# A change to a kernel

A Trainium2 kernel in raw Bass. Each change is traced through the code before it is run; then its result is given, and at the end why.

## The inputs

From the reference program:

~~~python
D_MODEL = 1024
BATCH = 1
SEQ = 256
DEPTH = 2
N_MIXERS = 4
Q_BLOCK = 128
GATHER_CHUNK = 16
MAX_POS_OFFSET = 4096
MLA_HEADS = 8
MLA_NOPE = 128
MLA_ROPE = 64
MLA_V = 128
MLA_Q_RANK = 256
MLA_KV_RANK = 256
ROPE_BASE = 10000.0
MOBA_HEADS = 8
MOBA_HD = 128
MOBA_BLOCK = 256
MOBA_TOPK = 3
NSA_HEADS = 8
NSA_GROUPS = 2
NSA_HD = 128
NSA_CMP_LEN = 32
NSA_CMP_STRIDE = 16
NSA_SEL_BLOCK = 64
NSA_SEL_TOPN = 16
NSA_WINDOW = 512
NSA_FORCE_BONUS = 100.0
SB_HEADS = 8
SB_HD = 128
D_FF = 2816
CONV_W = 3
LN_EPS = 1e-5
RMS_EPS = 1e-6
NEG = -1e30
TINY = 1e-30
DEEPNORM_ALPHA = (2 * DEPTH) ** 0.25
DEEPNORM_BETA = (8 * DEPTH) ** -0.25
HEAD_DIM = 64
A_Q_HEADS = 8
A_KV_HEADS = 2
A_GROUP = A_Q_HEADS // A_KV_HEADS
WINDOW = 128
BLOCK = 128
B_HEADS = 8
A_WIDTH = A_Q_HEADS * HEAD_DIM
A_KV_WIDTH = A_KV_HEADS * HEAD_DIM
B_WIDTH = B_HEADS * HEAD_DIM
ATTN_WIDTH = A_WIDTH + B_WIDTH
ATTN_IN = sum(ATTN_SPLITS)
REL_BUCKETS = 32
REL_MAX_EXACT = 16
REL_MAX_DIST = 128
LRU_BLOCKS = 8
def setup_inputs(seed=0):
    out = dict(first_inputs(seed))
    for name, value in second_inputs(seed + 1).items():
        if name != "x":
            out[name + "_2"] = value
    return out
def setup_inputs(seed=0):
    import zlib
    import numpy as np
    out = dict(_drawn_inputs(seed))
    spreads = {}
    factors = {'ffn_conv_b': 8.0,
     'mla_q_norm': 8.0,
     'mla_kv_norm': 8.0,
     'rel_bias_2': 8.0,
     'norm_g_2': 7.186,
     'ada_b_2': 3.603,
     'attn_sinks_2': 64.0,
     'attn_b_f_2': 4.105,
     'lru_conv_b_2': 6.17,
     'lru_w_a_2': 3.219,
     'lru_b_a_2': 64.0,
     'lru_b_x_2': 33.728}
    for name, (base, spread) in spreads.items():
        noise = np.random.default_rng([zlib.crc32(name.encode()), seed]).standard_normal(out[name].shape)
        drawn = base * np.exp(spread * noise) if base else spread * noise
        out[name] = __import__('jax').numpy.asarray(drawn.astype(out[name].dtype))
    for name, factor in factors.items():
        out[name] = (out[name] * factor).astype(out[name].dtype)
    return out
~~~

## The kernel

This version passes the check below. Parts that the changes do not touch are left out, as marked.

~~~python
from contextlib import ExitStack
import numpy as np
import concourse.bass as bass
from concourse import mybir
P = 128
D = 1024
KT = D // P
S = 256
QB = S // P
DFF = 2816
FT = DFF // P
FI = FT // 2
HEADS = 8
NOPE, ROPE, VD = 128, 64, 128
MLA_RANK = 256
HD2 = 64
CONV2 = 4
BUCKETS, EXACT, MAXDIST = 32, 16, 128
ALPHA = 4.0 ** 0.25
LN_EPS, RMS_EPS = 1e-5, 1e-6
NEG = -1e30
CAUSAL = P + S
# ... lines 23 to 30 left out
AX = mybir.AxisListType
# ... lines 32 to 34 left out
RAW = 3
UNITS = 6
UL = 1024
AHEAD = UNITS - 1
MODRAW = 2
SD = 3
SKEW = 8
TAIL = 3
C_ID, C_SWAP32, C_SWAP64, C_DUP, C_DUPS = (i * P for i in range(5))
C_MASK = 5 * P
C_COL = C_MASK + CAUSAL
C_SELF, C_SEL1 = C_COL + 6, C_COL + 14
C_BUCKET = C_COL + 22
C_END = C_BUCKET + 2 * S
PB = [
    [("c", 8), ("c_2", 8), ("q_norm", 2), ("kv_norm", 2), ("norm_g", 16), ("final_g", 8), ("conv2_w", 32),
     ("conv2_b", 8), ("b_a", 8), ("b_x", 8), ("lam", 8)],
    [("mod_b", 96)],
    [("ada_b", 48), ("ln_g", 32), ("ln_b", 32)],
    [("conv_w0", 66), ("conv_b0", 22)],
# ... lines 55 to 87 left out
def weight_stream(w):
    out = []
    def cols(key, src, n0, n=256, copies=1):
        out.append((key, [(src[:, n0:n0 + n].rearrange("(k p) c -> p k c", p=P), i * n) for i in range(copies)],
                    n * copies))
# ... lines 93 to 95 left out
    def ffn(i):
        for it in range(FI + 1):
            if it < FI:
                cols(("ffa", i, it), w["ffn_w_in"][i], it * 256)
                cols(("ffb", i, it), w["ffn_w_in"][i], DFF + it * 256)
            if it:
# ... lines 102 to 110 stand in the diff
            if name == "uq":
                src = src.rearrange("(k p) (h c) -> p k h c", p=P, h=4)
                out.append(((name, j), [(src[:, k:k + 1, :, a:b], at) for k in range(2)
                                        for a, b, at in ((0, NOPE, 0), (NOPE, NOPE + ROPE, 4 * NOPE))], width))
# ... lines 115 to 119 left out
        for part in range(3):
# ... lines 121 to 148 left out
def modulation_stream(w):
    mod, ada = w["mod_w"], w["ada_w_2"]
    out = []
    def rows(g, parts):
        for k in range(KT):
            out.append((g, k, [(src[k * P:(k + 1) * P, a:b], at) for src, a, b, at in parts]))
    groups = [
        [(mod[0], 0, 2048, 0)], [(mod[0], 2048, 4096, 0)], [(mod[0], 4096, 5120, 0)], [(mod[0], 5120, 6144, 0)],
        [(mod[1], 0, 2048, 0)], [(mod[1], 2048, 4096, 0)], [(mod[1], 4096, 6144, 0)],
        [(ada[0], 0, 2048, 0)],
        [(ada[0], 2048, 3072, 0)],
# ... lines 160 to 184 stand in the diff
        if n in early:
            mod_landed.append(16)
        else:
            count[mod_slot[n]] += 16 * len(parts)
            mod_landed.append(count[mod_slot[n]])
    with ExitStack() as ctx:
        def sb(name, shape, dt=F32):
            return ctx.enter_context(nc.sbuf_tensor(name, shape, dt))
        sems = {}
        def sem(name):
            if name not in sems:
                sems[name] = ctx.enter_context(nc.semaphore(name))
            return sems[name]
        raw = sb("raw", [P, RAW, 2 * UL])
        modraw = sb("modraw", [P, MODRAW, 2048])
        w_hi = sb("w_hi", [P, UNITS, UL], F32R)
        w_lo = sb("w_lo", [P, UNITS, UL], F32R)
        h_hi = sb("h_hi", [P, KT * S], F32R)
        h_lo = sb("h_lo", [P, KT * S], F32R)
# ... lines 204 to 207 left out
        modsum = sb("modsum", [P, 2048])
        qz = sb("qz", [P, KT * S])
        kk = sb("kk", [P, 12 * S])
        vv = sb("vv", [P, 2 * 12 * P])
        of = sb("of", [P, KT * S])
        bias = sb("bias", [P, 8 * S])
        prob = sb("prob", [P, SD * CAUSAL])
        probT = sb("probT", [P, 2 * CAUSAL])
        cst = sb("cst", [P, C_BUCKET])
        cols = sb("cols", [P, 5 * P])
        modc = sb("modc", [P, NG * 16])
        lncol = sb("lncol", [P, 12 * KT])
        nstat = sb("nstat", [P, 2 * 24])
        ones = sb("ones", [P, P])
        stat = sb("stat", [P, SD * 12])
        sinks = sb("sinks", [P, 8])
        small = sb("small", [P, 96])
        bf = sb("bf", [16, 1])
        rstd = sb("rstd", [P, 2 * S])
        relb = sb("relb", [BUCKETS + 1, 8])
        posq_i = sb("posq_i", [P, 2], I32)
        ebias = nc.dram_tensor("ebias", [8, SKEW, CAUSAL], F32, kind="Internal").ap()
        bank = [ctx.enter_context(nc.psum_tensor(f"bank{i}", [P, 512], F32)) for i in range(8)]
        def tiles(t, a, b):
            return t[:, a * S:b * S]
# ... lines 233 to 238 left out
        def const(at, n=1):
# ... lines 240 to 242 left out
        prow = kk[:, 0:5 * P]
        cos, sin, pos, angle = (tiles(bias, i, i + 1) for i in (0, 1, 6, 7))
        dist = bias[:, 2 * S:2 * S + CAUSAL]
        turns = bias[:, 4 * S:5 * S]
        pos_i = vv[:, 2048:2048 + S].bitcast(I32)
        alibi = [vv[:, (t * 12 + 8) * P:(t * 12 + 8) * P + CAUSAL] for t in range(2)]
        mask = const(C_MASK, CAUSAL)
        ident = const(C_ID, P)
        half = [const(C_COL + 2), const(C_COL + 3)]
        hf = kk[:, 4 * S:12 * S]
        conv = kk[:, 8 * S:12 * S]
# ... lines 254 to 260 stand in the diff
        def xrows(t, h=None):
            return x[:, t * D:(t + 1) * D] if h is None else x[:, t * D + 512 * h:t * D + 512 * h + 512]
        def qrows(t, h):
            return qz[:, t * D + 512 * h:t * D + 512 * h + 512]
# ... lines 265 to 272 left out
        N_DUMMY, N_EPS = 20, 21
        turn_index = {n: i for i, n in enumerate(sorted((0, 1, 2, 4, 5)))}
        def nst(t, a, n=1):
            return nstat[:, 24 * t + a:24 * t + a + n]
# ... lines 277 to 285 left out
        pcol = {}
        for b, rows in enumerate(PB):
            at = b * P
            for name, n in rows:
                pcol[name] = cols[:, at:at + n]
                at += n
        c_act = small[:, 0:16]
# ... lines 293 to 310 stand in the diff
        turn_keys += [(n, m) for n in ("a_q", "b_q", "b_k", "b_v") for m in range(2)]
        turn_keys += [(n, m) for n in ("a_gate", "xr", "l_gate") for m in range(4)]
        turn_banks = [0, 1, 2, 3, 0, 1, 2, 3, 7, 4, 5, 6] + [0, 1, 2, 3, 4, 5, 6, 7, 4, 5] + [6, 7, 4, 5]
# ... lines 314 to 323 left out
        }
        gate_raw = [None, tiles(qz, 0, 2), tiles(qz, 2, 4), tiles(kk, 0, 2)]
# ... lines 326 to 370 stand in the diff
                    sp.dma_start(out[0, t * P:(t + 1) * P, 512 * h:512 * h + 512], qrows(t, h)).then_inc(
                        sem("stored"), 16)
            sp.wait_ge(sem("stored"), 64)
        N_PARAM = sum(len(rows) for rows in PB) - 2
        @block.gpsimd
        def _(pool):
            pool.memset(ones[:, :], 1.0).then_inc(sem("ones"), 1)
# ... lines 378 to 392 stand in the diff
            modulation(KT, 4 * KT)
            pool.wait_ge(sem("dist_ready"), 2)
# ... lines 395 to 409 left out
            pool.memset(vv[:, :], 0.0).then_inc(sem("vv_zero"), 1)
# ... lines 411 to 413 left out
            for a in range(0, P, SKEW):
                src = bass.AP(ebias.tensor, P - 1 - a, [[CAUSAL - 1, SKEW], [SKEW * CAUSAL, 8], [1, S]])
                pool.dma_start(grid(bias[a:a + SKEW, :], 8), src).then_inc(sem("bias_in"), 16)
# ... lines 417 to 425 left out
        def _(pe):
            fold_n = [0]
            def start_unit(u):
                pe.wait_ge(sem("w_hi_ready"), u + 1)
                pe.wait_ge(sem("w_lo_ready"), u + 1)
            def feature_product(dst, u, cut, a_hi, a_lo, first, last):
                pe.matmul(dst, cut(hi(u)), a_hi, start=first, stop=False, skip_group_check=True)
                pe.matmul(dst, cut(hi(u)), a_lo, start=False, stop=False, skip_group_check=True)
                return pe.matmul(dst, cut(lo(u)), a_hi, start=False, stop=last, skip_group_check=True)
# ... lines 435 to 438 left out
            def columns_unit(key, i, dst, a, width=256, e=None):
                u = unit0(*key) + i
                step = min(width, P)
                start_unit(u)
                for k in range(4):
                    kt = 4 * i + k
                    if e is not None:
                        pe.wait_ge(sem("h_ready"), 8 * e + kt + 1)
# ... lines 447 to 451 left out
                ins.then_inc(sem("w_used"), 1)
            def columns_chunk(key, dst, a, width=256, e=None):
                for i in range(2):
                    columns_unit(key, i, dst, a, width, e)
# ... lines 456 to 464 left out
                ins.then_inc(sem("w_used"), 1)
# ... lines 466 to 478 left out
            def fold(g, b, parts=range(4)):
                pe.wait_ge(sem("mod_summed"), mod_end[g])
                for part in parts[:mod_width[g] // (4 * P)]:
                    n = fold_n[0]
                    if n >= len(b):
                        pe.wait_ge(sem("fold_summed"), n - len(b) + 1)
                    if part in row_parts.get(g, ()):
                        ins = pe.matmul(bank[b[n % len(b)]][:, :], ones[:, :], modacc[g][:, part * 512:part * 512 + 512],
                                        start=True, stop=True)
                    else:
                        for i in range(4):
                            at = (4 * part + i) * P
                            ins = pe.transpose(bank[b[n % len(b)]][:, i * P:(i + 1) * P], modacc[g][:, at:at + P], ident)
                    ins.then_inc(sem("fold_turned"), 1)
                    fold_n[0] += 1
# ... lines 494 to 500 left out
                pe.wait_ge(sem("fold_summed"), fold_n[0])
# ... lines 502 to 588 left out
                ins.then_inc(sem("w_used"), 1)
# ... lines 590 to 602 left out
                            ins.then_inc(sem("w_used"), 1)
                    ins.then_inc(sem("w_used" if (t, h) == BLOCKS[-1] else "acc_done"), 1)
            def ffn(l):
                for i in range(FI + 1):
# ... lines 607 to 621 left out
                    if i:
                        u0 = unit0("ffo", l, i - 1)
                        pe.wait_ge(sem("ff_g_ready"), n)
                        slot = lambda u: 2 * ((n - 1) % 2) + u - u0
                        if i < FI:
                            for u in (u0, u0 + 1):
# ... lines 628 to 631 left out
                                if not deferred:
                                    ins.then_inc(sem("w_used"), 1)
                        else:
# ... lines 635 to 641 left out
                            row_block(unit0("ffo", l, FI - 2) + 1, (o_hi, o_lo), held, 1, 1, False, False).then_inc(sem("w_used"), 1)
                            row_block(u0, (o_hi, o_lo), slot(u0), 1, 1, False, False).then_inc(sem("w_used"), 1)
                            row_block(u0 + 1, (o_hi, o_lo), slot(u0 + 1), 1, 1, False, True).then_inc(sem("w_used"), 1)
# ... lines 645 to 653 stand in the diff
                ins = pe.transpose(bank[b // 4][:, (b % 4) * P:(b % 4) * P + n], prow[0:n, b * P:(b + 1) * P],
                                   cst[0:n, C_ID:C_ID + n])
            ins.then_inc(sem("params_turned"), 1)
            pe.wait_ge(sem("x_in"), 16)
            for m in range(KT):
                for t in range(2):
                    at = (m % 2) * S + t * P
# ... lines 661 to 679 stand in the diff
                for m in range(2):
# ... lines 681 to 686 stand in the diff
                ins = pe.matmul(bank[4][:, i * S:(i + 1) * S], cst[0:64, at:at + P], tiles(kk, 4, 5)[0:64, :],
                                start=True, stop=True)
            ins.then_inc(sem("kr_spread"), 1)
            pe.wait_ge(sem("c_ready"), 2)
            def uq(j):
# ... lines 692 to 694 left out
                for u in (u0, u0 + 1):
                    start_unit(u)
                    kt = u - u0
# ... lines 698 to 706 left out
                    ins.then_inc(sem("w_used"), 1)
# ... lines 708 to 735 left out
                ins.then_inc(sem("w_used"), 1)
# ... lines 737 to 766 left out
                    pe.wait_ge(sem("fold_summed"), fold_n[0])
# ... lines 768 to 786 left out
                    pe.wait_ge(sem("fold_summed"), fold_n[0])
# ... lines 788 to 820 left out
            pe.wait_ge(sem("fold_summed"), fold_n[0])
# ... lines 822 to 847 left out
                    pe.wait_ge(sem("fold_summed"), fold_n[0])
# ... lines 849 to 866 left out
                    ins.then_inc(sem("w_used"), 1)
# ... lines 868 to 886 left out
        def _(act):
            nxt = [0]
            def ahead(u):
                while nxt[0] <= min(u, NU - 1):
                    v = nxt[0]
                    act.wait_ge(sem(f"w_in{v // 2 % RAW}_{v % 2}"), landed[v // 2])
                    if v >= UNITS:
                        act.wait_ge(sem("w_used"), v - UNITS + 1)
                    act.activation(hi(v), raw_unit(v), ACT.Copy).then_inc(sem("w_hi_ready"), 1)
                    nxt[0] += 1
            def product(*key):
                u = unit0(*key) + 1
                ahead(u + AHEAD)
                act.wait_ge(sem("w_used"), u + 1)
            def h_high(e, m, src):
                act.activation(tiles(h_hi, m, m + 1), tiles(src, m, m + 1), ACT.Identity,
                               bias=lncol[:, 16 * e + 8 + m:16 * e + 9 + m],
                               scale=lncol[:, 16 * e + m:16 * e + m + 1]).then_inc(sem("h_hi_ready"), 1)
# ... lines 905 to 944 left out
                act.wait_ge(sem("coefs"), e + 1)
# ... lines 946 to 999 left out
            def attention(kind, pair, beside=lambda t: None):
# ... lines 1001 to 1003 left out
                for t in range(-1, HEADS + 2):
# ... lines 1005 to 1013 left out
                    if t + 1 < HEADS:
# ... lines 1015 to 1022 left out
                        if kind == "swa":
                            act.activation(st[:, 8:10], st[:, 2:4], ACT.Exp,
                                           bias=sinks[:, t + 1:t + 2]).then_inc(sem("sink_ready"), 1)
# ... lines 1026 to 1028 left out
                    if t >= 2:
# ... lines 1030 to 1034 left out
                        elif h % 2:
                            act.wait_ge(sem("head_out"), h0 + h + 1)
                            n = h // 2 + (4 if kind == "fgt" else 0)
                            act.activation(tiles(of, n, n + 1), bank[3][:, 0:S], ACT.Copy).then_inc(
                                sem("pair_read"), 1)
                    if t + 1 < HEADS:
# ... lines 1041 to 1044 left out
                        act.activation(p[:, 0:P], p[:, 0:P], ACT.Copy, scale=st[:, 6:7]).then_inc(
                            sem("prob_part"), 1)
                        act.activation(p[:, P:CAUSAL], p[:, P:CAUSAL], ACT.Copy, scale=st[:, 7:8]).then_inc(
                            sem("prob_ready"), 1)
            def ffn(l):
                w2, cb = pcol[f"conv_w{l}"], pcol[f"conv_b{l}"]
                for i in range(FI):
                    n = l * FI + i
                    if l == 1 and i == FI - 1:
                        act.wait_ge(sem("fold_turned"), parts_before[8])
                        ln_rows(3)
                    product("ffa", l, i)
                    for t in range(2):
                        f = 2 * i + t
                        s = 2 * (n % 2) + t
                        act.activation(tiles(conv, s, s + 1), bank[0][:, t * S:(t + 1) * S], ACT.Identity,
                                       bias=cb[:, f:f + 1], scale=w2[:, 2 * FT + f:2 * FT + f + 1]).then_inc(
# ... lines 1062 to 1067 left out
                        sqrt_table()
                    product("ffb", l, i)
                    act.wait_ge(sem("ff_gated"), n + 1)
# ... lines 1071 to 1078 stand in the diff
                "conv2_b": w["lru_conv_b_2"], "b_a": w["lru_b_a_2"], "b_x": w["lru_b_x_2"],
                "lam": w["lru_lambda_2"], "mod_b": w["mod_b"], "ada_b": w["ada_b_2"], "ln_g": w["ln_g"],
# ... lines 1081 to 1087 stand in the diff
                    if name in ("c", "c_2"):
                        at += n
                        continue
# ... lines 1091 to 1097 left out
            for b, rows in enumerate(PB):
                n = sum(r[1] for r in rows)
                act.activation(cols[:, b * P:b * P + n], bank[b // 4][:, (b % 4) * P:(b % 4) * P + n],
                               ACT.Copy).then_inc(sem("cols_ready"), 1)
# ... lines 1102 to 1117 stand in the diff
                    product("mla_in", 2)
                    act.activation(tiles(kk, 4, 5)[0:64, :], bank[2][0:64, 0:S], ACT.Copy).then_inc(
                        sem("kr_copied"), 1)
                act.wait_ge(sem("c_summed"), j + 1)
                act.activation(tiles(rstd, j, j + 1), bank[3][:, j * S:(j + 1) * S], ACT.Sqrt, bias=RMS_EPS,
                               scale=1.0 / MLA_RANK).then_inc(sem("c_rooted"), 1)
# ... lines 1124 to 1128 left out
            act.activation(cos, cos, ACT.Sin).then_inc(sem("rotary"), 1)
            act.activation(sin, sin, ACT.Sin, scale=const(C_COL + 1)).then_inc(sem("rotary"), 1)
            def ukv_out(j):
# ... lines 1132 to 1134 left out
                for t, b in enumerate(((2, 4), (6, 7))[j]):
                    at = (t * 12 + 4 * j) * P
                    act.activation(vv[:, at:at + 4 * P], bank[b][:, :], ACT.Copy).then_inc(sem("ukv_copied"), 1)
            for j in range(2):
                product("uq", j)
                act.activation(tiles(qz, 4 * j, 4 * j + 2), bank[5][:, :], ACT.Copy).then_inc(sem("uq_copied"), 1)
                act.activation(tiles(qz, 4 * j + 2, 4 * j + 4), bank[6][:, :], ACT.Copy).then_inc(sem("uq_copied"), 1)
                if j:
                    act.wait_ge(sem("q_rotated"), 1)
                act.activation(tiles(of, 4, 6), bank[7][:, :], ACT.Copy).then_inc(sem("uq_copied"), 1)
# ... lines 1145 to 1147 left out
            def mla_beside(t):
                if t == 2:
                    act.wait_ge(sem("w_used"), unit0("ukv", 1) + 2)
# ... lines 1151 to 1163 left out
            def moba_out(i):
                m, part = i // 3, i % 3
# ... lines 1166 to 1178 left out
                    act.wait_ge(sem("h_ready"), 24)
# ... lines 1180 to 1182 left out
                    act.wait_ge(sem("w_used"), unit0("moba_in", 9) + t)
# ... lines 1184 to 1194 left out
            act.wait_ge(sem("attn_in"), 16 * 3)
# ... lines 1196 to 1227 left out
                    act.wait_ge(sem("w_used"), unit0("b_q", 0) + t)
# ... lines 1229 to 1246 left out
                    act.wait_ge(sem("w_used"), unit0("a_gate", 1) + t)
# ... lines 1248 to 1270 left out
                    act.wait_ge(sem("h_ready"), 48)
# ... lines 1272 to 1336 left out
        def _(dve):
            nxt, mod_n, fold_n, chain = [0], [0], [0], [0]
            def link(ins):
                chain[0] += 1
                ins.then_inc(sem("vec_step"), 1)
                dve.wait_ge(sem("vec_step"), chain[0])
            def magnitude(dst, src):
                return dve.scalar_tensor_tensor(dst, src, -1.0, src, ALU.mult, ALU.max)
            def ahead(u):
                while nxt[0] <= min(u, NU - 1):
                    v = nxt[0]
                    dve.wait_ge(sem("w_hi_ready"), v + 1)
                    dve.tensor_tensor(lo(v), raw_unit(v), hi(v).bitcast(F32), ALU.subtract).then_inc(
                        sem("w_lo_ready"), 1)
                    nxt[0] += 1
            def product(*key):
                u = unit0(*key) + 1
                ahead(u + AHEAD)
                dve.wait_ge(sem("w_used"), u + 1)
# ... lines 1356 to 1359 left out
            def modulate(count):
                for n in range(mod_n[0], mod_n[0] + count):
                    g, k, _ = mods[n]
                    width = mod_width[g]
                    acc = modacc[g][:, 0:width]
# ... lines 1365 to 1370 stand in the diff
                            dve.wait_ge(sem("fold_turned"), parts_before[last_sum[g] + 1])
                        ins = dve.tensor_scalar(acc, src, ck, None, ALU.mult)
                    else:
                        dve.wait_ge(sem("mod_summed"), n)
                        ins = dve.scalar_tensor_tensor(acc, src, ck, acc, ALU.mult, ALU.add)
                    ins.then_inc(sem("mod_summed"), 1)
                mod_n[0] += count
            def fold(g, b, parts=range(4)):
                width = mod_width[g] // (4 * P)
                rows = row_parts.get(g, ())
                for part in parts[:width]:
                    n = fold_n[0]
                    dve.wait_ge(sem("fold_turned"), n + 1)
                    src = bank[b[n % len(b)]][:, :]
                    if part in rows:
                        dve.wait_ge(sem("grow_in"), 16 * gate_of[g] + 16)
                        dst = grow[:, part % 2 * 512:part % 2 * 512 + 512]
                        dve.tensor_tensor(dst, src, dst, ALU.add).then_inc(sem("fold_summed"), 1)
                    else:
                        at = 16 * g + 4 * part
                        dve.tensor_reduce(modc[:, at:at + 4], src.rearrange("p (i c) -> p i c", i=4),
                                          AX.X, ALU.add).then_inc(sem("fold_summed"), 1)
# ... lines 1393 to 1396 left out
                dve.wait_ge(sem("fold_summed"), fold_n[0])
                name, r, n = fold_bias[g]
                at = 16 * g + 4 * own[0]
                link(dve.tensor_tensor(modc[:, at:at + n], modc[:, at:at + n], pcol[name][:, r:r + n], ALU.add))
            def mod8(g, half):
                return modc[:, 16 * g + 8 * half:16 * g + 8 * half + 8]
            def coefficients(e, shift, scale, gain=None, offset=None):
                cs, ct = lncol[:, 16 * e:16 * e + 8], lncol[:, 16 * e + 8:16 * e + 16]
                link(dve.tensor_scalar(cs, scale, 1.0, None, ALU.add))
                if offset is not None:
                    link(dve.tensor_tensor(ct, offset, cs, ALU.mult))
                    link(dve.tensor_tensor(ct, ct, shift, ALU.add))
                else:
                    link(dve.tensor_copy(ct, shift))
                if gain is not None:
                    link(dve.tensor_tensor(cs, cs, gain, ALU.mult))
                dve.nop().then_inc(sem("coefs"), 1)
            def h_full(e, m, src):
                dve.tensor_scalar(tiles(hf, m, m + 1), src, lncol[:, 16 * e + m:16 * e + m + 1],
                                  lncol[:, 16 * e + 8 + m:16 * e + 9 + m], ALU.mult, ALU.add).then_inc(
                                      sem("h_full"), 1)
            def h_low(e, m):
                dve.wait_ge(sem("h_full"), 8 * e + m + 1)
                dve.wait_ge(sem("h_hi_ready"), 8 * e + m + 1)
                dve.tensor_tensor(tiles(h_lo, m, m + 1), tiles(hf, m, m + 1),
                                  tiles(h_hi, m, m + 1).bitcast(F32), ALU.subtract).then_inc(sem("h_ready"), 1)
# ... lines 1423 to 1430 left out
                    dve.wait_ge(sem("fold_summed"), fold_n[0])
# ... lines 1432 to 1434 left out
                    dve.wait_ge(sem("w_used"), last_unit[p] + 1)
# ... lines 1436 to 1480 left out
                                      tiles(h_hi, m, m + 1).bitcast(F32), ALU.subtract).then_inc(sem("h_ready"), 1)
# ... lines 1482 to 1647 left out
            def angles(dst, quarter):
                link(dve.tensor_scalar(turns, angle, 1 / (2 * np.pi), quarter, ALU.mult, ALU.add))
                link(dve.tensor_scalar(turns, turns, MAGIC, None, ALU.add))
                link(dve.tensor_scalar(turns, turns, -MAGIC, None, ALU.add))
                src = angle
                for part in TURN:
                    link(dve.scalar_tensor_tensor(dst, turns, -part, src, ALU.mult, ALU.add))
                    src = dst
# ... lines 1656 to 1686 stand in the diff
                dve.wait_ge(sem("c_rooted"), j + 1)
                link(dve.reciprocal(tiles(rstd, j, j + 1), tiles(rstd, j, j + 1)))
                g = pcol["kv_norm" if j else "q_norm"]
# ... lines 1690 to 1705 left out
            dve.tensor_scalar(tiles(of, 7, 8), tiles(kk, 7, 8), half[1], None, ALU.mult).then_inc(
                sem("kr_ready"), 1)
            def rotate(j):
# ... lines 1709 to 1713 left out
                dve.tensor_tensor(tiles(of, 2 * j, 2 * j + 2), tiles(kk, 8, 10), tiles(kk, 10, 12),
                                  ALU.add).then_inc(sem("q_rotated"), 1)
            product("uq", 0)
            modulate(1)
# ... lines 1718 to 1723 stand in the diff
                link(magnitude(dist[:, a:b], dist[:, a:b]))
                dve.tensor_tensor(dist[:, a:b], dist[:, a:b], mask[:, a:b], ALU.subtract).then_inc(
                    sem("dist_ready"), 1)
# ... lines 1727 to 1796 left out
            dve.wait_ge(sem("attn_in"), 16 * 3)
# ... lines 1798 to 1865 left out
                dve.wait_ge(sem("w_used"), u + 1)
# ... lines 1867 to 1964 left out
    consts = nc.dram_tensor("in_constants", table.shape, F32, kind="ExternalInput").ap()
# ... lines 1966 to 1969 left out
~~~

## The check

Each version is built for the chip and then run in the instruction-level simulator with its race detector on. The run must end, and the outputs must be finite and agree with the reference within bounds. A version can fail by a data race, a semaphore race, a deadlock, NaN or inf, wrong values, a read of memory that it has not written, or a refusal by the build. The simulator fills memory that was never written with NaN and refuses most reads of bytes that still belong to an earlier tile. The race detector takes semaphore waits and drains, with what follows from them, as order. Queue order serves between TensorE's matmuls and transposes, except in the row-tile case below; on another engine it does not order a compute instruction's write after an earlier compute instruction's read, whatever the distance. It also counts as data races, when nothing orders them, two engines on one PSUM bank and 32-partition quadrant, reads included; two matmuls from different row tiles of one tiling mode into one bank and quadrant; and two Pool instructions in which different Q7 cores both read or both write the same 16 partitions, the cores being counted from each operand's start partition. A wait on an engine's compute instruction covers its earlier compute instructions. Most reads of SBUF or PSUM bytes last written under another tensor's name are refused, padding included.

## Change 1, to the kernel above

~~~diff
--- before.py
+++ after.py
@@ -102,9 +102,10 @@
                 src = w["ffn_w_out"][i][(it - 1) * 256:it * 256, :]
                 out.append((("ffo", i, it - 1), [(src.rearrange("(k p) c -> p k c", p=P), 0)], 1024))
     mla_in = w["mla_w_in"][0]
-    cols(("mla_in", 0), mla_in, 0)
-    cols(("mla_in", 1), mla_in, 256)
-    cols(("mla_in", 2), mla_in, 512, 64)
+    by_row = mla_in.rearrange("(k p) c -> p k c", p=P)
+    q, kv, kr = ([by_row[:, 4 * i:4 * i + 4, a:b] for i in range(2)] for a, b in ((0, 256), (256, 512), (512, 576)))
+    for m, pair in enumerate(((q[0], kv[0]), (kr[0], q[1]), (kv[1], kr[1]))):
+        out.append((("mla_in", m), [(src, 0) for src in pair], 256))
     for j in range(2):
         for name, width in (("uq", 768), ("ukv", 1024)):
             src = w[f"mla_w_{name}"][0][:, j * width:(j + 1) * width]
@@ -160,25 +161,33 @@
         [(ada[1], 0, 2048, 0)],
         [(ada[1], 2048, 3072, 0)],
     ]
-    for g in range(len(groups)):
+    by_half = mod[0].rearrange("(k p) c -> k p c", p=P)[:, :, 0:2048].rearrange("k p (n h c) -> k p n h c", n=2, h=2)
+    for k in range(KT):
+        out.append((0, k, [(by_half[k, :, :, 1], 0)]))
+    for g in range(1, len(groups)):
         rows(g, groups[g])
-    return out
+    return out, [by_half[k, :, :, 0] for k in range(KT)]
 def build(nc, w, consts, out):
     chunks = weight_stream(w)
     chunk_of = {key: n for n, (key, _, _) in enumerate(chunks)}
     row_tiles = [2 if key[0] in ("uq", "ukv", "ffo", "mla_o", "moba_o", "attn_o", "lru_o") else KT
                  for key, _, _ in chunks]
     length = [k * width for k, (_, _, width) in zip(row_tiles, chunks)]
-    mods = modulation_stream(w)
+    unit_len = [n // 2 for n in length for _ in range(2)]
+    paired = ("mla_in", "wax")
+    for n, (key, parts, _) in enumerate(chunks):
+        if key[0] in paired:
+            unit_len[2 * n:2 * n + 2] = [src.shape[1] * src.shape[2] for src, _ in parts]
+    mods, first_half = modulation_stream(w)
     NG = 1 + max(g for g, _, _ in mods)
     NU = 2 * len(chunks)
     def unit0(*key):
         return 2 * chunk_of[key]
     landed, count = [], [0] * RAW
     for n, (key, parts, _) in enumerate(chunks):
-        count[n % RAW] += 16 * {"uq": 2, "wax": 1}.get(key[0], len(parts))
+        count[n % RAW] += 16 * {"uq": 2, "wax": 1, "mla_in": 1}.get(key[0], len(parts))
         landed.append(count[n % RAW])
-    early = range(MODRAW, MODRAW + RAW + 1)
+    early = range(KT)
     mod_slot = [n % MODRAW for n in range(len(mods))]
     mod_landed, count = [], [0] * MODRAW
     for n, (_, _, parts) in enumerate(mods):
@@ -254,7 +263,8 @@
         ranks = kk[:, 8 * S:12 * S]
         gated = kk[:, 4 * S:8 * S]
         modacc = [of[:, :] if g in (3, 5, 7) else kk[:, 8 * S:12 * S] if g == 2 else modsum[:, :] for g in range(NG)]
-        mod_width = [max(sum(src.shape[1] for src, _ in parts) for h, _, parts in mods if h == g) for g in range(NG)]
+        mod_width = [D] + [max(sum(src.shape[1] for src, _ in parts) for h, _, parts in mods if h == g)
+                           for g in range(1, NG)]
         mod_end = [1 + max(n for n, (h, _, _) in enumerate(mods) if h == g) for g in range(NG)]
         parts_before = [sum(mod_width[:g]) // (4 * P) for g in range(NG)]
         row_parts = {1: (0, 1), 3: (0, 1), 5: (0, 1), 6: (2, 3), 8: (0, 1), 10: (0, 1)}
@@ -293,18 +303,15 @@
         lam8 = small[:, 16:24]
         posq = small[:, 24:26]
         def unit_ap(ring, u):
-            n = u // 2
-            half_len = length[n] // 2
-            return ring[:, (u % UNITS) * UL:(u % UNITS) * UL + half_len]
+            return ring[:, (u % UNITS) * UL:(u % UNITS) * UL + unit_len[u]]
         w_hi_f, w_lo_f = w_hi[:, :, :].rearrange("p a b -> p (a b)"), w_lo[:, :, :].rearrange("p a b -> p (a b)")
         def hi(u):
             return unit_ap(w_hi_f, u)
         def lo(u):
             return unit_ap(w_lo_f, u)
         def raw_unit(u):
-            n = u // 2
-            half_len = length[n] // 2
-            return raw[:, n % RAW, (u % 2) * half_len:(u % 2 + 1) * half_len]
+            at = (u % 2) * unit_len[u - 1]
+            return raw[:, u // 2 % RAW, at:at + unit_len[u]]
         HEAD = {"mla": 0, "moba": 8, "swa": 16, "fgt": 24}
         SCALE = {"mla": (NOPE + ROPE) ** -0.5, "moba": 128 ** -0.5, "swa": HD2 ** -0.5, "fgt": HD2 ** -0.5}
         turn_keys = [("moba_in", i) for i in range(12)] + [("f", 0), ("a_kv", 0)]
@@ -326,45 +333,71 @@
         row_units = {"mla_o": 5, "moba_o": 4, "attn_o": 2, "lru_o": 0}
         gate_banks = [[(5, 6), (7, 3)], [(1, 5), (6, 7)]]
         l_gate_banks = [4, 0, 2, 3]
+        def row_halves(ap):
+            return ap.rearrange("p (n c) -> p n c", n=2)
+        def first_slot(k):
+            return modraw[:, k // 2, k % 2 * D:k % 2 * D + D] if k < 4 else (vv, of)[k // 2 - 2][:, k % 2 * D:k % 2 * D + D]
         def early_slot(n):
-            return raw[:, n - MODRAW, :] if n < MODRAW + RAW else vv[:, 0:2048]
+            return bias[:, n * D:n * D + D] if n < 2 else first_slot(n - 2)
+        def of_half(ap, i):
+            return ap.rearrange("p (n h c) -> p n h c", n=2, h=2)[:, :, i]
         block = ctx.enter_context(nc.Block())
         @block.sync
         def _(sp):
-            for i, name in enumerate(("c", "c_2")):
-                sp.dma_start(prow[8 * i:8 * i + 8, 0:P],
-                             w[name].rearrange("a (n q) -> (a n) q", q=P)).then_inc(sem("c_in"), 16)
-            sp.dma_start(cst[:, C_ID:C_ID + P], consts[:, C_ID:C_ID + P]).then_inc(sem("ident_in"), 16)
-            sp.dma_start(pos_i, w["positions"].broadcast_to([P, S])).then_inc(sem("pos_in"), 16)
-            sp.dma_start(posq_i[:, :], w["positions"][0].rearrange("(t p) -> p t", p=P), allow_slow_non_contiguous=True).then_inc(sem("pos_in"), 16)
-            sp.dma_start(cst[:, P:C_BUCKET], consts[:, P:C_BUCKET]).then_inc(sem("const_in"), 16)
-            sp.dma_start(prob[0:BUCKETS + 1, 0:2 * S],
-                         consts[0:BUCKETS + 1, C_BUCKET:C_END]).then_inc(sem("buckets_in"), 16)
-            for n in early:
-                sp.dma_start(early_slot(n), mods[n][2][0][0]).then_inc(sem(f"mod_early{n}"), 16)
-            sp.dma_start(x[:, :].rearrange("p (t f) -> p t f", t=2),
-                         w["x"][0].rearrange("(t p) f -> p t f", p=P)).then_inc(sem("x_in"), 16)
-            sp.dma_start(sinks[:, :], w["attn_sinks_2"].broadcast_to([P, 8])).then_inc(sem("attn_in"), 16)
-            for i in range(2):
-                sp.dma_start(bf[8 * i:8 * i + 8, :], w["attn_b_f_2"].rearrange("a b -> b a"), allow_slow_non_contiguous=True).then_inc(
-                    sem("attn_in"), 16)
-            for n, (key, parts, width) in enumerate(chunks):
-                if n < RAW:
-                    sp.wait_ge(sem("mod_summed"), early[n] + 1)
-                else:
-                    sp.wait_ge(sem("w_lo_ready"), 2 * (n - RAW) + 2)
+            def weights(n, halves=range(2)):
+                key, parts, width = chunks[n]
+                if key[0] in paired:
+                    for i in halves:
+                        src = parts[i][0]
+                        dst = raw_unit(2 * n + i).rearrange("p (k c) -> p k c", c=src.shape[2])
+                        sp.dma_start(dst, src).then_inc(sem(f"w_in{n % RAW}_{i}"), 16)
+                    return
                 dst = raw[:, n % RAW, 0:length[n]].rearrange("p (k c) -> p k c", c=width)
                 rows = row_tiles[n] // 2
                 for i, (src, at) in enumerate(parts):
                     if key[0] == "uq":
                         to = dst[:, i // 2, at:at + 4 * src.shape[3]].rearrange("p (h c) -> p h c", h=4)
                         sp.dma_start(to, src[:, 0]).then_inc(sem(f"w_in{n % RAW}_{i // 2}"), 16)
-                    elif key[0] == "wax":
-                        sp.dma_start(dst[:, i * rows:(i + 1) * rows, :], src).then_inc(sem(f"w_in{n % RAW}_{i}"), 16)
                     else:
-                        for j in range(2):
+                        for j in halves:
                             sp.dma_start(dst[:, j * rows:(j + 1) * rows, at:at + src.shape[2]],
                                          src[:, j * rows:(j + 1) * rows]).then_inc(sem(f"w_in{n % RAW}_{j}"), 16)
+            def first_modulation(k):
+                sp.dma_start(row_halves(first_slot(k)), first_half[k]).then_inc(sem(f"first_in{k}"), 16)
+            for i, name in enumerate(("c", "c_2")):
+                sp.dma_start(prow[8 * i:8 * i + 8, 0:P],
+                             w[name].rearrange("a (n q) -> (a n) q", q=P)).then_inc(sem("c_in"), 16)
+            sp.dma_start(cst[:, C_ID:C_ID + P], consts[:, C_ID:C_ID + P]).then_inc(sem("ident_in"), 16)
+            first_modulation(0)
+            first_modulation(2)
+            sp.dma_start(x[:, :].rearrange("p (t f) -> p t f", t=2),
+                         w["x"][0].rearrange("(t p) f -> p t f", p=P)).then_inc(sem("x_in"), 16)
+            first_modulation(4)
+            weights(0, (0,))
+            first_modulation(6)
+            weights(0, (1,))
+            for n in (0, 2):
+                if n:
+                    sp.wait_ge(sem("first_summed"), n - 1)
+                sp.dma_start(row_halves(early_slot(n)), mods[n][2][0][0]).then_inc(sem(f"mod_early{n}"), 16)
+            weights(1)
+            for n in (4, 6):
+                sp.wait_ge(sem("first_summed"), n - 1)
+                sp.dma_start(row_halves(early_slot(n)), mods[n][2][0][0]).then_inc(sem(f"mod_early{n}"), 16)
+            weights(2)
+            sp.dma_start(pos_i, w["positions"].broadcast_to([P, S])).then_inc(sem("pos_in"), 16)
+            sp.dma_start(posq_i[:, :], w["positions"][0].rearrange("(t p) -> p t", p=P), allow_slow_non_contiguous=True).then_inc(sem("pos_in"), 16)
+            sp.dma_start(cst[:, C_COL:C_BUCKET], consts[:, C_COL:C_BUCKET]).then_inc(sem("columns_in"), 16)
+            sp.dma_start(prob[0:BUCKETS + 1, 0:2 * S],
+                         consts[0:BUCKETS + 1, C_BUCKET:C_END]).then_inc(sem("buckets_in"), 16)
+            sp.dma_start(cst[:, P:C_COL], consts[:, P:C_COL]).then_inc(sem("const_in"), 16)
+            sp.dma_start(sinks[:, :], w["attn_sinks_2"].broadcast_to([P, 8])).then_inc(sem("attn_in"), 16)
+            for i in range(2):
+                sp.dma_start(bf[8 * i:8 * i + 8, :], w["attn_b_f_2"].rearrange("a b -> b a"), allow_slow_non_contiguous=True).then_inc(
+                    sem("attn_in"), 16)
+            for n in range(RAW, len(chunks)):
+                sp.wait_ge(sem("w_lo_ready"), 2 * (n - RAW) + 2)
+                weights(n)
             for t in range(2):
                 for h in range(2):
                     sp.wait_ge(sem("out_rows"), 2 * t + h + 1)
@@ -378,15 +411,17 @@
             def modulation(a, b):
                 for n in range(a, b):
                     slot = mod_slot[n]
-                    if n > MODRAW:
-                        last = n - MODRAW if n - MODRAW not in early else slot
-                        pool.wait_ge(sem("mod_summed"), last + 1)
+                    pool.wait_ge(sem("mod_summed"), {KT: 4, KT + 1: 6}.get(n, n - MODRAW + 1))
                     for src, at in mods[n][2]:
                         pool.dma_start(modraw[:, slot, at:at + src.shape[1]], src).then_inc(
                             sem(f"mod_in{slot}"), 16)
-            modulation(0, MODRAW)
+            for k in (1, 3, 5, 7):
+                pool.dma_start(row_halves(first_slot(k)), first_half[k]).then_inc(sem(f"first_in{k}"), 16)
             pool.dma_start(relb[0:BUCKETS, :], w["rel_bias_2"]).then_inc(sem("relb_in"), 16)
-            modulation(early[-1] + 1, KT)
+            for n in (1, 3, 5, 7):
+                if n > 1:
+                    pool.wait_ge(sem("first_summed"), n - 1)
+                pool.dma_start(row_halves(early_slot(n)), mods[n][2][0][0]).then_inc(sem(f"mod_early{n}"), 16)
             pool.wait_ge(sem("bias_row"), 1)
             pool.dma_start(ebias, probT[0:8, 0:CAUSAL].rearrange("h (q j) -> h q j", q=1).broadcast_to(
                 [8, SKEW, CAUSAL])).then_inc(sem("ebias_out"), 16)
@@ -645,9 +680,6 @@
             pe.wait_ge(sem("ident_in"), 16)
             pe.wait_ge(sem("c_in"), 32)
             pe.transpose(bank[3][:, 0:16], prow[0:16, 0:P], cst[0:16, C_ID:C_ID + 16]).then_inc(sem("c_turned"), 1)
-            pe.wait_ge(sem("const_in"), 16)
-            pe.wait_ge(sem("buckets_in"), 16)
-            pe.wait_ge(sem("ones"), 2)
             pe.wait_ge(sem("params_in"), 16 * N_PARAM)
             for b, rows in enumerate(PB):
                 n = sum(r[1] for r in rows)
@@ -661,19 +693,25 @@
                     ins = pe.transpose(bank[4 + m // 2][:, at:at + P], x[:, t * D + m * P:t * D + (m + 1) * P],
                                        ident)
                 ins.then_inc(sem("x_turned"), 1)
-            pe.wait_ge(sem("c_act"), 1)
-            pe.wait_ge(sem("relb_in"), 16)
-            pe.matmul(bank[3][0:8, :], relb[:, :], prob[0:BUCKETS + 1, 0:2 * S], start=True,
-                      stop=True).then_inc(sem("bias_turned"), 1)
-            pe.wait_ge(sem("cols_ready"), 5)
-            fold(0, (2, 0))
+            pe.wait_ge(sem("first_summed"), KT)
             for j in range(2):
-                columns_chunk(("mla_in", j), bank[j], (h_hi, h_lo), e=None if j else 0)
-            pe.wait_ge(sem("fold_summed"), 4)
-            pe.wait_ge(sem("bias_row"), 1)
-            for j in range(2):
-                if j:
-                    columns_chunk(("mla_in", 2), bank[2], (h_hi, h_lo), 64)
+                for i in range(4):
+                    at = (8 * j + i) * P
+                    ins = pe.transpose(bank[2 + j][:, i * P:(i + 1) * P], modsum[:, at:at + P], ident)
+                ins.then_inc(sem("first_turned"), 1)
+            def mla_unit(u, dst, i, width=256):
+                step = min(width, P)
+                start_unit(u)
+                for k in range(4):
+                    kt = 4 * i + k
+                    pe.wait_ge(sem("h_ready"), kt + 1)
+                    for f in range(width // step):
+                        at = k * width + f * step
+                        ins = feature_product(dst[0:step, f * S:(f + 1) * S], u, lambda r: r[:, at:at + step],
+                                              tiles(h_hi, kt, kt + 1), tiles(h_lo, kt, kt + 1), kt == 0 and f == 0,
+                                              kt == KT - 1)
+                ins.then_inc(sem("w_used"), 1)
+            def rank_sum(j):
                 pe.wait_ge(sem("c_squared"), j + 1)
                 if j:
                     pe.wait_ge(sem("c_rooted"), 1)
@@ -681,6 +719,26 @@
                     ins = pe.matmul(bank[3][:, j * S:(j + 1) * S], ones[:, :], tiles(kk, 2 * j + m, 2 * j + m + 1),
                                     start=m == 0, stop=m == 1)
                 ins.then_inc(sem("c_summed"), 1)
+            pe.wait_ge(sem("cols_ready"), 5)
+            mla_unit(0, bank[0], 0)
+            mla_unit(1, bank[1], 0)
+            mla_unit(2, bank[2], 0, 64)
+            pe.wait_ge(sem("x_copied"), 4)
+            fold(0, (4, 5), (1, 3))
+            pe.wait_ge(sem("relb_in"), 16)
+            pe.wait_ge(sem("buckets_in"), 16)
+            pe.wait_ge(sem("ones"), 1)
+            pe.wait_ge(sem("relb_pad"), 1)
+            pe.matmul(bank[3][0:8, :], relb[:, :], prob[0:BUCKETS + 1, 0:2 * S], start=True,
+                      stop=True).then_inc(sem("bias_turned"), 1)
+            mla_unit(3, bank[0], 1)
+            mla_unit(4, bank[1], 1)
+            pe.wait_ge(sem("bias_row"), 1)
+            rank_sum(0)
+            mla_unit(5, bank[2], 1, 64)
+            rank_sum(1)
+            pe.wait_ge(sem("fold_summed"), 2)
+            pe.wait_ge(sem("const_in"), 16)
             pe.wait_ge(sem("kr_copied"), 1)
             pe.wait_ge(sem("x_copied"), 4)
             for i, at in enumerate((C_DUP, C_DUPS)):
@@ -1071,8 +1129,8 @@
                     act.activation(tiles(o_hi, s, s + 2), tiles(gated, s, s + 2), ACT.Copy).then_inc(
                         sem("ff_g_hi"), 1)
                 ahead(last_unit[2 * l + 1] + TAIL)
-            act.wait_ge(sem("c_turned"), 1)
-            act.activation(c_act, bank[3][:, 0:16], ACT.Silu).then_inc(sem("c_act"), 1)
+            act.wait_ge(sem("ones"), 1)
+            act.activation(nst(1, N_DUMMY), ones[:, 0:1], ACT.Silu)
             srcs = {
                 "c": w["c"], "c_2": w["c_2"], "q_norm": w["mla_q_norm"], "kv_norm": w["mla_kv_norm"],
                 "norm_g": w["norm_g_2"], "final_g": w["final_g_2"], "conv2_w": w["lru_conv_w_2"],
@@ -1081,7 +1139,10 @@
                 "ln_b": w["ln_b"], "conv_w0": w["ffn_conv_w"][0], "conv_b0": w["ffn_conv_b"][0:1],
                 "conv_w1": w["ffn_conv_w"][1], "conv_b1": w["ffn_conv_b"][1:2],
             }
-            for b, rows in enumerate(PB):
+            for b, rows in ((1, PB[1]), (2, PB[2]), (0, PB[0]), (3, PB[3]), (4, PB[4])):
+                if b == 0:
+                    act.wait_ge(sem("c_turned"), 1)
+                    act.activation(c_act, bank[3][:, 0:16], ACT.Silu).then_inc(sem("c_act"), 1)
                 at = 0
                 for name, n in rows:
                     s = srcs[name]
@@ -1102,16 +1163,23 @@
             for m in range(4):
                 act.wait_ge(sem("x_turned"), 2 * m + 2)
                 act.activation(tiles(qz, 2 * m, 2 * m + 2), bank[4 + m][:, :], ACT.Copy).then_inc(sem("x_copied"), 1)
+            ahead(1)
+            def first_rows(i):
+                act.wait_ge(sem("first_coefs"), i + 1)
+                for m in range(4 * i, 4 * i + 4):
+                    act.activation(tiles(hf, m, m + 1), tiles(qz, m, m + 1), ACT.Identity, bias=lncol[:, 8 + m:9 + m],
+                                   scale=lncol[:, m:m + 1]).then_inc(sem("h_full"), 1)
+                    h_high(0, m, qz)
+            first_rows(0)
+            ahead(AHEAD)
+            first_rows(1)
+            ahead(UNITS + 1)
             act.wait_ge(sem("bias_turned"), 1)
             act.activation(probT[0:8, 0:2 * S], bank[3][0:8, :], ACT.Copy, scale=1 / SCALE["swa"]).then_inc(
                 sem("bias_row"), 1)
-            ahead(AHEAD)
-            for m in range(KT):
-                act.wait_ge(sem("h_full"), m + 1)
-                h_high(0, m, qz)
             gate_bias(0)
             for j in range(2):
-                product("mla_in", j)
+                act.wait_ge(sem("w_used"), 4 + j)
                 act.activation(tiles(kk, 2 * j, 2 * j + 2), bank[j][:, :], ACT.Square).then_inc(sem("c_squared"), 1)
             for j in range(2):
                 if j:
@@ -1365,6 +1433,8 @@
                     ck = c_act[:, (8 if g >= 7 else 0) + k:(8 if g >= 7 else 0) + k + 1]
                     slot = mod_slot[n]
                     src = early_slot(n) if n in early else modraw[:, slot, 0:width]
+                    if g == 0:
+                        acc, src = of_half(modsum[:, :], 1), row_halves(src)
                     dve.wait_ge(sem(f"mod_early{n}" if n in early else f"mod_in{slot}"), mod_landed[n])
                     if k == 0:
                         if g in last_sum:
@@ -1656,31 +1726,59 @@
                 link(dve.tensor_scalar(dst, dst, quarter * 2 * np.pi, PI_DOWN, ALU.add, ALU.min))
                 dve.tensor_scalar(dst, dst, -PI_DOWN, None, ALU.max).then_inc(sem("turned_angles"), 1)
             link(dve.memset(nst(0, N_EPS), LN_EPS))
-            dve.memset(relb[BUCKETS:BUCKETS + 1, :], NEG).then_inc(sem("ones"), 1)
+            dve.memset(relb[BUCKETS:BUCKETS + 1, :], NEG).then_inc(sem("relb_pad"), 1)
             dve.wait_ge(sem("c_act"), 1)
-            modulate(3)
+            for k in range(KT):
+                acc, src = of_half(modsum[:, :], 0), row_halves(first_slot(k))
+                dve.wait_ge(sem(f"first_in{k}"), 16)
+                if k == 0:
+                    ins = dve.tensor_scalar(acc, src, c_act[:, 0:1], None, ALU.mult)
+                else:
+                    dve.wait_ge(sem("first_summed"), k)
+                    ins = dve.scalar_tensor_tensor(acc, src, c_act[:, k:k + 1], acc, ALU.mult, ALU.add)
+                ins.then_inc(sem("first_summed"), 1)
+            def first_coefficients(i):
+                columns = of_half(modc[:, 0:16], i)
+                link(dve.tensor_tensor(columns, columns, of_half(pcol["mod_b"][:, 0:16], i), ALU.add))
+                link(dve.tensor_scalar(lncol[:, 4 * i:4 * i + 4], modc[:, 8 + 4 * i:12 + 4 * i], 1.0, None, ALU.add))
+                dve.tensor_copy(lncol[:, 8 + 4 * i:12 + 4 * i], modc[:, 4 * i:4 * i + 4]).then_inc(sem("first_coefs"), 1)
+            def first_rows(i):
+                for m in range(4 * i, 4 * i + 4):
+                    h_low(0, m)
+            ahead(0)
+            for j in range(2):
+                dve.wait_ge(sem("first_turned"), j + 1)
+                dve.tensor_reduce(modc[:, 8 * j:8 * j + 4], bank[2 + j][:, :].rearrange("p (i c) -> p i c", i=4), AX.X,
+                                  ALU.add).then_inc(sem("first_folded"), 1)
+            dve.wait_ge(sem("first_folded"), 2)
+            dve.wait_ge(sem("cols_ready"), 5)
+            first_coefficients(0)
+            modulate(1)
+            first_rows(0)
+            ahead(1)
+            modulate(KT - 1)
+            ahead(2)
+            for part in (1, 3):
+                n = fold_n[0]
+                dve.wait_ge(sem("fold_turned"), n + 1)
+                dve.tensor_reduce(modc[:, 4 * part:4 * part + 4], bank[4 + n][:, :].rearrange("p (i c) -> p i c", i=4),
+                                  AX.X, ALU.add).then_inc(sem("fold_summed"), 1)
+                fold_n[0] += 1
+            dve.wait_ge(sem("fold_summed"), 2)
+            first_coefficients(1)
+            dve.nop().then_inc(sem("coefs"), 1)
+            ahead(3)
+            first_rows(1)
+            ahead(AHEAD)
             dve.wait_ge(sem("pos_in"), 16 * 2)
-            dve.wait_ge(sem("const_in"), 16)
+            dve.wait_ge(sem("columns_in"), 16)
             link(dve.tensor_copy(pos, pos_i))
             link(dve.tensor_copy(posq, posq_i[:, :]))
             link(dve.tensor_scalar(angle, pos, const(C_COL), None, ALU.mult))
+            angles(sin, 0.0)
+            angles(cos, 0.25)
+            ahead(UNITS + 1)
             modulate(1)
-            angles(sin, 0.0)
-            modulate(2)
-            angles(cos, 0.25)
-            modulate(2)
-            fold(0, (2, 0))
-            coefficients(0, mod8(0, 0), mod8(0, 1))
-            ahead(0)
-            for m in range(KT + 1):
-                if m < KT:
-                    dve.wait_ge(sem("x_copied"), m // 2 + 1)
-                    h_full(0, m, tiles(qz, m, m + 1))
-                if m:
-                    h_low(0, m - 1)
-            product("mla_in", 0)
-            modulate(1)
-            product("mla_in", 1)
             for j in range(2):
                 if j:
                     product("mla_in", 2)
@@ -1718,6 +1816,7 @@
             rotate(0)
             modulate(1)
             product("ukv", 0)
+            dve.wait_ge(sem("const_in"), 16)
             causal = lambda t: (mask[:, 0:P], mask[:, P:CAUSAL])
             for t, (a, b) in enumerate(((0, P), (P, CAUSAL))):
                 link(dve.tensor_scalar(dist[:, a:b], pos[:, 0:b - a], posq[:, t:t + 1], None, ALU.subtract))
~~~

### Trace

1. Hunks in order.
- `mla_in` chunks become pairs (q0,kv0), (kr0,q1), (kv1,kr1).
- Group 0 splits into `first_half` (h=0) and `mods[0..7]` (h=1); `unit_len`, `landed`, `early = range(KT)`.
- `mod_width[0] = D`; `unit_ap`, `raw_unit` use `unit_len`.
- SP: `first_slot`, `early_slot` in `modraw`, `vv`, `of`, `bias`; `const_in` split, `columns_in` new.
- Pool: odd first and early loads; new `mod_summed` waits.
- PE: three waits moved; transposes into banks 2, 3; `mla_unit` into banks 0, 1, 2; fold into banks 4, 5; bias matmul in bank 3.
- ACT: dummy Silu, parameter order, `first_rows` writes `hf`.
- DVE: first sums, `first_coefficients`, reordered angles, `relb_pad`.

2. Unit lengths. Units 0..5 are 1024, 1024, 256, 1024, 1024, 256. `raw_unit(3)` is 256:1280, `raw_unit(5)` is 1024:1280, both inside 2048. `mla_unit(2, ..., 64)` cuts `k*64`, ending at 256. One DMA per `w_in{n}_{i}` gives 16, matching `"mla_in": 1`; chunk 3 (`uq`) lands at 16+32 = 48 and is issued after `w_lo_ready` 2. The `wax` sources are left out.

3. Slots. `first_slot` 0..3 are `modraw[0]` halves and `modraw[1]` halves, 4, 5 are `vv[0:2048]`, 6, 7 are `of[0:2048]`. `pos_i` starts at `vv` 2048: no overlap. `early_slot(n)` for n≥2 reuses `first_slot(n-2)`, read by sum k=n-2, which brings `first_summed` to n-1. SP (n=2, 4, 6) waits 1, 3, 5; Pool (n=3, 5, 7) waits 2, 4, 6. Each matches. Modulation n=8 overwrites `modraw[0]`, holding early 2, 3: waits `mod_summed` 4. n=9 overwrites early 4, 5: waits 6. n=10 waits 9, n=31 waits 30. Every first or early load has its own `first_in{k}` or `mod_early{n}` at 16.

4. `bias` holds early 0, 1 over all 2048 columns, and DVE later writes `pos`, `angle`, `turns`, `sin`, `cos` there. Write after read on one engine? `dve.wait_ge(sem("mod_summed"), n)` reaches 7 inside `modulate(KT - 1)`, which covers reads 0 and 1. The two `angles` calls are now adjacent: the last read of `turns` is in a `link`, and the unlinked final instruction touches only `sin`.

5. Values. `of_half(modsum, 0)` is columns 0:512 and 1024:1536; PE turns `(8*j+i)*P`, the same ranges, after `first_summed` 8. Half 1 is 512:1024 and 1536:2048; `fold(0, (4, 5), (1, 3))` takes `parts[:2]` = 1, 3, after `mod_summed` 8. Reductions land in `modc` 0:4, 8:12, then 4:8, 12:16; `mod_b` is cut by the same `of_half`. `lncol[4i..]` gets scale+1 from `modc[8+4i..]`, `lncol[8+4i..]` the shift, as `coefficients(0, mod8(0, 0), mod8(0, 1))` did. `parts_before[1]` = 2 equals the two `fold_turned` increments. Modulations consumed: 3+1+2+2+1 = 9 before, 1+7+1 = 9 now. `coefs` still gets its first increment.

6. ACT reads `qz` in `first_rows`, written by its own copies, and the `x_copied` wait went with the removed DVE loop. Is the read ordered? ACT issues `ahead(1)` after the four copies; DVE's `ahead(0)` waits `w_hi_ready` 1, which covers ACT's earlier instructions; DVE then increments `first_coefs`, and `act.wait_ge(sem("first_coefs"), i + 1)` precedes the read. The chain is complete. The same wait covers `lncol`; half 1 is written in columns disjoint from those ACT reads for half 0. `hf` starts at `kk` 1024, beyond `prow` (0:640).

7. Banks.
- Bank 3 transposes against ACT's `c_act` read: DVE waits `c_act`, PE waits `first_summed` 8.
- Banks 0, 1 against the `cols` copies: `cols_ready` 5.
- `mla_unit(2)` into bank 2 and the bias matmul into bank 3 against DVE's reductions: `dve.wait_ge(sem("first_folded"), 2)` precedes `h_low`, and PE waits `h_ready`.
- Fold into 4, 5: `x_copied` 4; the later bank 4 matmul: `fold_summed` 2.
- `rank_sum(0)` waits `bias_row` 1; `rank_sum(1)` waits `c_rooted` 1.
- ACT squares bank 0 at `w_used` 4 (unit 3) and bank 1 at 5 (unit 4), the last writers. Bank 2 is copied at `w_used` 6.
- The removed DVE `product("mla_in", 0/1)` waits: `c_rooted` j+1 follows `c_summed`, issued after units 3 and 4.

8. Accumulation. `start` is set only at kt=0, f=0 of each bank. The Trainium skill, "PSUM — Partial Sum Buffer", states that this clears the bits of the whole bank on the written quadrants, so f=1 overwrites at first touch. Between units 0..2 and 3..5 the only `start=True` work goes to banks 4, 5, 3, so the three open groups keep their bits.

9. Constants. Early PE work uses only `ident` and the identity corner (`ident_in`). Dup matrices follow `const_in`; `const(C_COL)` and `half` follow DVE's `columns_in`; `mask` follows the added `const_in` wait. `ones` now has one printed incrementer, Pool, and both waits ask for 1; `relb_pad` 1 and `relb_in` 16 guard `relb`. The dummy Silu reads `ones` after its wait and writes `nstat` column 44, apart from the memset at 21; DVE's `c_act` wait covers it.

10. Progress. `c_turned` needs only SP's first DMAs, so `c_act` and the first sums run; SP then issues chunks 1, 2 by `first_summed` 5. DVE: `ahead(0)`, coefficients 0; ACT rows 0..3, units 2..5; DVE `h_ready` 4, `w_lo_ready` 3; PE units 0..2, fold; DVE coefficients 1, `ahead(3)`, `h_ready` 8, `ahead(5)`. ACT `ahead(7)` needs `w_used` 2 and chunk 3, both available, then gives `bias_row`; this frees PE's `rank_sum(0)` and Pool's n=8 load, which DVE needs only afterwards. `product("mla_in", 2)` runs `ahead(10)`: `w_used` 5, chunk 5 after `w_lo_ready` 6. No cycle appears. The body of `gate_bias(0)` is left out.

11. Later reuse. ACT's copy into `kk` tile 4 (`hf` tile 0) follows `w_used` 6, which follows `h_ready`. Group 1 overwrites `modsum` after `fold_turned` 2 if `last_sum` names group 0; that table is left out. `fold_n` now stands at 2 rather than 4 on both engines; later bank lists are left out. About 18 semaphores are added; the total cannot be formed. No SBUF tensor is added.

12. Weighing. The printed lines show no fault. The riskiest new access is ACT's read of `qz` in `first_rows`, closed by DVE's `ahead(0)` wait on `w_hi_ready` followed by `act.wait_ge(sem("first_coefs"), i + 1)`. Remaining risk lies in unseen folds, `wax` shapes and the semaphore count. The forecast is a pass.

Verdict before the run: it passes the check (chance of passing: 77 in 100).

### Result

The version passed the check. It also gave the right result on a Trainium2 chip.

## Why change 1 passed

A near version read memory that it had not written, or went out of bounds:

~~~text
RuntimeError: Attempt to read data for sbuf tensor nstat (id: 28) accessed memory that's uninitialized
~~~

From that version to this one:

~~~diff
--- before.py
+++ after.py
@@ -728,5 +728,6 @@
             pe.wait_ge(sem("relb_in"), 16)
             pe.wait_ge(sem("buckets_in"), 16)
-            pe.wait_ge(sem("ones"), 2)
+            pe.wait_ge(sem("ones"), 1)
+            pe.wait_ge(sem("relb_pad"), 1)
             pe.matmul(bank[3][0:8, :], relb[:, :], prob[0:BUCKETS + 1, 0:2 * S], start=True,
                       stop=True).then_inc(sem("bias_turned"), 1)
@@ -1129,5 +1130,6 @@
                         sem("ff_g_hi"), 1)
                 ahead(last_unit[2 * l + 1] + TAIL)
-            act.activation(nst(1, N_DUMMY), nst(1, N_DUMMY), ACT.Silu)
+            act.wait_ge(sem("ones"), 1)
+            act.activation(nst(1, N_DUMMY), ones[:, 0:1], ACT.Silu)
             srcs = {
                 "c": w["c"], "c_2": w["c_2"], "q_norm": w["mla_q_norm"], "kv_norm": w["mla_kv_norm"],
@@ -1725,5 +1727,5 @@
                 dve.tensor_scalar(dst, dst, -PI_DOWN, None, ALU.max).then_inc(sem("turned_angles"), 1)
             link(dve.memset(nst(0, N_EPS), LN_EPS))
-            dve.memset(relb[BUCKETS:BUCKETS + 1, :], NEG).then_inc(sem("ones"), 1)
+            dve.memset(relb[BUCKETS:BUCKETS + 1, :], NEG).then_inc(sem("relb_pad"), 1)
             dve.wait_ge(sem("c_act"), 1)
             for k in range(KT):
~~~

The most fragile new line is ScalarE's added dummy activation, `act.activation(nst(1, N_DUMMY), ones[:, 0:1], ACT.Silu)`. It still needs an input that has been written.

The near version read `nst(1, N_DUMMY)` itself, which is `nstat` column 24·1+20 = 44. The only printed earlier write to `nstat` is `dve.memset(nst(0, N_EPS), LN_EPS)`, column 21. The message names `nstat` as read uninitialized. It names no instruction, but this Silu is the only read of `nstat` that differs between the two versions. The deciding rule comes from the check and the message: most reads of memory never written fail, whatever the value is used for.

The passing version reads `ones`, which Pool's `memset` fills, behind `act.wait_ge(sem("ones"), 1)`. That wait means "Pool's memset is done" only because DVE's `relb` memset now increments `relb_pad` instead of `ones`. TensorE accordingly waits `ones` 1 and `relb_pad` 1 where it waited `ones` 2. With both memsets on `ones`, either increment could meet a wait for 1, likely a semaphore race (not run).

The near version was not shown on a chip; no printed line reads column 44 for a result.

The trace in hindsight. Step 9 closed the place where the near version broke: the Silu reads `ones` after its wait, `ones` has one printed incrementer, and columns 44 and 21 recount correctly. Step 12 ranked ACT's read of `qz` as riskiest instead; its chain through `w_hi_ready` and `first_coefs` holds. Steps 2 (`wax` sources), 10 (`gate_bias(0)`) and 11 (`last_sum`, later fold banks, semaphore total) rested on left-out lines and said so. The pass settles those doubts: the build accepted the 18 added semaphores (8+4+6), and no race or deadlock arose there.

To carry over. When a change adds a dummy activation early in a kernel, check who writes its input bytes before it and which wait orders that write. If the new wait asks for less than a shared semaphore's total, check that every increment it does not mean to count is ordered after the wait or after the increments it counts.
